# A change to a kernel

A Trainium2 kernel in raw Bass. Each change is traced through the code before it is run; then its result is given, and at the end why.

## The inputs

From the reference program:

~~~python
D_MODEL = 1024
BATCH = 1
SEQ = 512
DEPTH = 1
DEC_BATCH = 1
DEC_SEQ = 64
PAST_LEN = 512
CHUNK = 64
Q_BLOCK = 128
EPS = 1e-6
R_HEADS = 4
R_DK = 128
R_DV = 2 * R_DK
ROPE_BASE = 10000.0
D_HEADS = 4
D_DH = 128
D_DV = 2 * D_DH
R_QK_W = R_HEADS * R_DK
R_V_W = R_HEADS * R_DV
D_QK_W = D_HEADS * 2 * D_DH
D_V_W = D_HEADS * D_DV
SPLITS = (R_QK_W, R_QK_W, R_V_W, R_V_W, D_QK_W, D_QK_W, D_V_W, D_MODEL, D_MODEL)
SPLIT_POINTS = tuple(int(s) for s in np.cumsum(SPLITS)[:-1])
IN_W = int(sum(SPLITS))
N_GROUPS = 4
EXP_PER_GROUP = 4
N_EXPERTS = N_GROUPS * EXP_PER_GROUP
TOP_K = 2
D_FF = 512
kernel_name = "hybrid_retention_diffattn_hmoe_stream_step"
F32 = jnp.float32
_drawn_inputs = setup_inputs
def setup_inputs(seed: int = 0) -> dict:
    key = jax.random.key(seed)
    ks = jax.random.split(key, 32)
    nrm = lambda k, shape, scale: jax.random.normal(k, shape, F32) * scale
    gain = lambda k, shape: 1.0 + 0.02 * jax.random.normal(k, shape, F32)
    L = DEPTH
    return {
        "x_prompt": nrm(ks[0], (BATCH, SEQ, D_MODEL), 1.0),
        "x_sample": nrm(ks[1], (DEC_BATCH, DEC_SEQ, D_MODEL), 1.0),
        "cache_k": nrm(ks[2], (L, DEC_BATCH, PAST_LEN, D_HEADS, 2 * D_DH), 1.0),
        "cache_v": nrm(ks[3], (L, DEC_BATCH, PAST_LEN, D_HEADS, D_DV), 1.0),
        "state_ret": nrm(ks[4], (L, DEC_BATCH, R_HEADS, R_DK, R_DV), 1.0),
        "g_mix": gain(ks[5], (L, D_MODEL)),
        "w_in": nrm(ks[6], (L, D_MODEL, IN_W), D_MODEL ** -0.5),
        "g_q": gain(ks[7], (L, D_DH)),
        "g_k": gain(ks[8], (L, D_DH)),
        "lambda_q1": nrm(ks[9], (L, D_DH), 0.1),
        "lambda_k1": nrm(ks[10], (L, D_DH), 0.1),
        "lambda_q2": nrm(ks[11], (L, D_DH), 0.1),
        "lambda_k2": nrm(ks[12], (L, D_DH), 0.1),
        "g_ret": gain(ks[13], (L, R_DV)),
        "w_ret_o": nrm(ks[14], (L, R_V_W, D_MODEL), R_V_W ** -0.5),
        "g_sub": gain(ks[15], (L, D_DV)),
        "w_diff_o": nrm(ks[16], (L, D_V_W, D_MODEL), D_V_W ** -0.5),
        "w_out": nrm(ks[17], (L, D_MODEL, D_MODEL), D_MODEL ** -0.5),
        "g_ffn": gain(ks[18], (L, D_MODEL)),
        "w_group": nrm(ks[19], (L, D_MODEL, N_GROUPS), D_MODEL ** -0.5),
        "b_group": nrm(ks[20], (L, N_GROUPS), 0.01),
        "w_expert": nrm(ks[21], (L, D_MODEL, N_EXPERTS), D_MODEL ** -0.5),
        "b_expert": nrm(ks[22], (L, N_EXPERTS), 0.01),
        "w_gate": nrm(ks[23], (L, N_EXPERTS, D_MODEL, D_FF), D_MODEL ** -0.5),
        "w_up": nrm(ks[24], (L, N_EXPERTS, D_MODEL, D_FF), D_MODEL ** -0.5),
        "w_down": nrm(ks[25], (L, N_EXPERTS, D_FF, D_MODEL), D_FF ** -0.5),
    }
def setup_inputs(seed=0):
    import zlib
    import numpy as np
    out = dict(_drawn_inputs(seed))
    spreads = {}
    factors = {'g_k': 2.703,
     'g_ret': 2.899,
     'g_sub': 7.526,
     'b_group': 18.273,
     'b_expert': 16.227,
     'g_ffn': 3.097}
    for name, (base, spread) in spreads.items():
        noise = np.random.default_rng([zlib.crc32(name.encode()), seed]).standard_normal(out[name].shape)
        drawn = base * np.exp(spread * noise) if base else spread * noise
        out[name] = __import__('jax').numpy.asarray(drawn.astype(out[name].dtype))
    for name, factor in factors.items():
        out[name] = (out[name] * factor).astype(out[name].dtype)
    return out
~~~

## The kernel

This version passes the check below. Parts that the changes do not touch are left out, as marked.

~~~python
import math
import numpy as np
import concourse.bass as bass
from concourse import mybir
P = 128
D_MODEL = 1024
PROMPT = 512
SAMPLE = 64
PAST = 512
CHUNK = 64
TT = 5
PT = PROMPT // P
ROWS = TT * P
REAL = PROMPT + SAMPLE
EPS = 1e-6
H = 4
DK = 128
DV = 256
IN_W = 8192
KC = D_MODEL // P
COLS = 512
NE, NG, EPG = 16, 4, 4
NR = NG + NE
POOL_SPLITS = 4
SR = 5
D_FF = 512
FK = D_FF // P
BLK = 2048
RAW, SPL = 6, 3
IN_CHUNKS = IN_W // COLS
OUT_CHUNKS = 3 * D_MODEL // COLS
CHUNKS = IN_CHUNKS + OUT_CHUNKS
BPC = D_MODEL * COLS // P // BLK
N0 = CHUNKS * BPC
EB = 6
PASS_BLOCKS = EB * NE
UNITS = H * TT
KEYS = PROMPT + PAST + SAMPLE
SC = DK ** -0.5
NEG = -1e30
HEAD_USES = 7
LAM_INIT = 0.8 - 0.6 * math.exp(0.0)
SINK = ROWS
SECTION = [("k", 4096, 0), ("k", 4608, 512), ("q", 3072, 0), ("q", 3584, 512), ("v", 5120, 0), ("v", 5632, 512),
           ("rq", 0, 0), ("rk", 512, 0), ("rv", 1024, 0), ("rv", 1536, 512), ("rg", 2048, 0), ("rg", 2560, 512),
           ("gr", 6144, 0), ("gr", 6656, 512), ("gd", 7168, 0), ("gd", 7680, 512)]
DVE_CHUNKS = [c for c, (kind, _, _) in enumerate(SECTION) if kind in ("k", "q", "rq", "rk")]
GAMMA = [1.0 - 2.0 ** (-5.0 - h) for h in range(H)]
def shape_constants():
# ... lines 50 to 52 left out
    gen = np.concatenate([np.eye(P), (p[:, None] < p[None, :]), np.ones((P, P)), np.tile(p, (P, 1)),
                          tok + 1, tok < REAL, (SINK + 1 + p)[:, None], np.tile([4, 3, 2, 1], (P, 1)),
                          np.tile(P * np.arange(TT), (P, 1))],
# ... lines 56 to 74 left out
class Steps:
    def __init__(self, eng, sem):
        self.eng, self.sem, self.n, self.base = eng, sem, 0, 0
    def __call__(self, ins):
        self.n += 1
        ins.then_inc(self.sem, 1)
        self.eng.wait_ge(self.sem, self.base + self.n)
def build(nc, a, o):
    f32, f32r, u32, i32 = mybir.dt.float32, mybir.dt.float32r, mybir.dt.uint32, mybir.dt.int32
    bf16 = mybir.dt.bfloat16
    ALU, ACT, AX = mybir.AluOpType, mybir.ActivationFunctionType, mybir.AxisListType
    end = [0]
    def at(name, shape, dt, offset):
        size = (2 if dt == mybir.dt.bfloat16 else 4) * int(np.prod(shape[1:]))
        end[0] = offset + (size + 31) // 32 * 32
        assert end[0] <= nc.sbuf_top, (name, end[0])
        return nc.alloc_sbuf_tensor_at(name, shape, dt, offset=offset)
    def after(name, shape, dt):
        return at(name, shape, dt, end[0])
# ... lines 94 to 96 left out
    BIG = end[0]
# ... lines 98 to 100 left out
    end[0] = BIG + 2 * 4 * KC * ROWS
    gen = after("gen", [P, 4 * P + 3 * TT + 5], f32)
    ident, tri, ones, iota = (gen[:, i * P:(i + 1) * P] for i in range(4))
# ... lines 104 to 109 left out
    GSUB = end[0] - 4 * DV
# ... lines 111 to 114 left out
    end[0] = GSUB + 4 * (DV + 2 * DK)
# ... lines 116 to 120 left out
    REGION = end[0]
    rot = at("rot", [P, 4, TT, DK // 2], f32, REGION)
    stage = after("stage", [P, 3, TT, COLS], f32)
    X_TOK = end[0]
# ... lines 125 to 130 left out
    EARLY = end[0] + 4096
# ... lines 132 to 137 left out
    FREE = end[0]
# ... lines 139 to 145 left out
    V_TOK = end[0]
# ... lines 147 to 159 left out
    ST_OFF = [0, 512, 896, 1152, 1280]
# ... lines 161 to 180 left out
    sel = after("sel", [P, TT, NE], bf16)[:, :, :]
    slot_rhs = after("slot_rhs", [P, TT, NE, SR], bf16)
    slot_tmp = after("slot_tmp", [P, 3, NE], f32)
    slot_w = after("slot_w", [P, NE], f32)
    g_idx = after("g_idx", [P, NE], u32)
    s_idx = after("s_idx", [P, NE], u32)
    g_cur, s_cur = after("g_cur", [P, 1], u32), after("s_cur", [P, 1], u32)
    w_cur = after("w_cur", [P, 1], f32)
    cmax = after("cmax", [P, 8], f32)
    npass = after("npass", [1, 1], i32)
    onehot = after("onehot", [P, 4, TT, P], bf16)
    assert end[0] <= FREE + 20480
    x_hi = at("x_hi", [P, KC, P], f32r, REGION)
    x_lo = after("x_lo", [P, KC, P], f32r)
    a_hi = after("a_hi", [P, FK, P], f32r)
    a_lo = after("a_lo", [P, FK, P], f32r)
    x_exp = after("x_exp", [P, D_MODEL], f32)
    silu = after("silu", [P, D_FF], f32)
    act_t = after("act_t", [P, D_FF], f32)
    y_exp = after("y_exp", [P, D_MODEL], f32)
    w_lo2 = after("w_lo2", [P, SPL, BLK], f32r)
    assert end[0] <= FREE + 9216
    w_hi2 = at("w_hi2", [P, SPL, BLK], f32r, BIG)
    ps = nc.alloc_psum_tensor("ps", [P, 8, COLS], f32)
    psf = ps[:, :, :].rearrange("p b c -> p (b c)")
    def scratch(name, rows, cols):
        return nc.dram_tensor(name, (rows, cols), f32, kind="Internal").ap()
    z = {"q": scratch("z_q", ROWS, D_MODEL), "rq": scratch("z_rq", ROWS, COLS), "rk": scratch("z_rk", ROWS, COLS),
         "rv": scratch("z_rv", ROWS, D_MODEL), "rg": scratch("z_rg", ROWS, D_MODEL),
         "gr": scratch("z_gr", ROWS, D_MODEL), "gd": scratch("z_gd", ROWS, D_MODEL),
         "k": o["k_new"], "v": o["v_new"]}
    h2_dram = scratch("h2_dram", ROWS, D_MODEL)
    y_dram = o["y"]
    def tiles(ap, c0, c1, t0=0, t1=TT):
        return ap[t0 * P:t1 * P, c0:c1].rearrange("(t p) c -> p t c", p=P)
    def sem(name):
        return nc.alloc_semaphore(name)
# ... lines 218 to 242 left out
    p_ready, p_evacuated = sem("p_ready"), sem("p_evacuated")
    h2_ready, wrs_ready, x2_squared = sem("h2_ready"), sem("wrs_ready"), sem("x2_squared")
    y_init, h2_stored, zero_ready = sem("y_init"), sem("h2_stored"), sem("zero_ready")
    logits_ready, route_act, route_dve = sem("logits_ready"), sem("route_act"), sem("route_dve")
    sel_ready, pos_ready, npass_ready = sem("sel_ready"), sem("pos_ready"), sem("npass_ready")
    onehot_ready, onehot_used, lists_ready = sem("onehot_ready"), sem("onehot_used"), sem("lists_ready")
    x_gathered, x_tr, xhi_ready, xlo_ready = sem("x_gathered"), sem("x_tr"), sem("xhi_ready"), sem("xlo_ready")
    silu_ready, act_ready = sem("silu_ready"), sem("act_ready")
    a_tr, ahi_ready, alo_ready = sem("a_tr"), sem("ahi_ready"), sem("alo_ready")
    y_evac, y_scattered, cur_ready = sem("y_evac"), sem("y_scattered"), sem("cur_ready")
    def chunk_block(n):
        c, half = divmod(n, BPC)
        if c < IN_CHUNKS:
            w, c0 = a["w_in"][0], SECTION[c][1]
        else:
            p, j = divmod(c - IN_CHUNKS, 2)
            w, c0 = a[("w_diff_o", "w_ret_o", "w_out")[p]][0], j * COLS
        return w[half * 512:(half + 1) * 512, c0:c0 + COLS].rearrange("(k p) c -> p k c", p=P)
    def raw_view(n, k):
        return raw[:, n % RAW, :].rearrange("p (k c) -> p k c", k=k)
    PASS0 = N0 - 2
    assert PASS0 % RAW == 0 and EB % RAW == 0 and RAW % SPL == 0 and PASS_BLOCKS % RAW == 0
    def number(j, i, q):
        return PASS0 + PASS_BLOCKS * j + EB * i + q
    def hi_of(q):
        return w_hi[:, q % SPL, :] if q % RAW < SPL or q < 0 else w_hi2[:, q % SPL, :]
    def lo_of(q):
        return w_lo[:, q % SPL, :] if q % RAW < SPL or q < 0 else w_lo2[:, q % SPL, :]
    def split_hi(act, j, i, q):
        n = number(j, i, q)
        act.wait_ge(raw_full[q % RAW], 16 * (PASS0 // RAW + NE * j + i + q // RAW + 1))
        if isinstance(n, int) and n < N0 + 4:
            if n >= SPL:
                act.wait_ge(blocks_used, min(n - SPL + 1, N0))
        else:
            act.wait_ge(blocks_used, n - 2 * SPL + 1)
        nc.scalar.copy(hi_of(q), raw[:, q % RAW, :]).then_inc(hi_ready, 1)
    def split_lo(dve, j, i, q):
        dve.wait_ge(hi_ready, number(j, i, q) + 1)
        nc.vector.tensor_tensor(lo_of(q), raw[:, q % RAW, :], hi_of(q).bitcast(f32),
                                ALU.subtract).then_inc(lo_ready, 1)
    def wait_product(eng, ready, chunks_before, c, t):
        if t < TT - 1:
            eng.wait_ge(ready, (TT - 1) * (c - chunks_before) + t + 1)
        else:
            eng.wait_ge(blocks_used, BPC * (c + 1))
    def product(out, s_h, s_l, w_h, w_l, first, last):
        nc.tensor.matmul(out, s_h, w_h, start=first, stop=False)
        nc.tensor.matmul(out, s_l, w_h, start=False, stop=False)
        return nc.tensor.matmul(out, s_h, w_l, start=False, stop=last)
    def mix_uses(g):
        return 2 if g % TT == PT else 1
    def head_transposed(h):
        return HEAD_USES * (h + 1) + sum(mix_uses(g) for g in range(TT * h - 1))
    def unit_transposed(g):
        heads = min((g + 1) // TT, H - 1) + 1
        return HEAD_USES * heads + sum(mix_uses(u) for u in range(g + 1))
    def unit_width(t):
        return (t + 1) * P if t < PT else PAST + SAMPLE
    def scores_view(g):
        t = g % TT
        if t < PT:
            return ps[:, 2 * (g % 2):2 * (g % 2) + 2, 0:unit_width(t)]
        return psf[:, 0:4 * COLS].rearrange("p (m c) -> p m c", m=2)[:, :, 0:unit_width(t)]
# ... lines 307 to 309 left out
    def _(sp):
        sp.dma_start(x_tok[:, 0, :], a["x_prompt"][0, 0:P, :]).then_inc(x_in[0], 16)
        sp.dma_start(gmix[:, :], a["g_mix"][0].partition_broadcast(P)).then_inc(gmix_in, 16)
        sp.dma_start(gen[:, :], a["c_gen"]).then_inc(gen_in, 16)
        for t in range(1, PT):
            sp.dma_start(x_tok[:, t, :], a["x_prompt"][0, t * P:(t + 1) * P, :]).then_inc(x_in[t], 16)
        sp.dma_start(raw_view(0, 4), chunk_block(0)).then_inc(raw_full[0], 16)
        sp.dma_start(x_tok[0:SAMPLE, PT, :], a["x_sample"][0]).then_inc(x_in[PT], 16)
        for n in range(1, N0):
            if n >= RAW:
                sp.wait_ge(lo_ready, n - RAW + 1)
            sp.dma_start(raw_view(n, 4), chunk_block(n)).then_inc(raw_full[n % RAW], 16)
        def expert_loads(base, i, q, kind, part):
            n = base + q
            sp.wait_ge(lo_ready, n - RAW + 1)
            w = a[kind][0]
            if kind == "w_down":
                src = w[bass.ds(i, 1), part * 256:(part + 1) * 256, :].rearrange("e (k p) c -> p (e k) c", p=P)
                dst = raw[:, q % RAW, :].rearrange("p (k c) -> p k c", k=2)
            else:
                src = w[bass.ds(i, 1), part * 512:(part + 1) * 512, :].rearrange("e (k p) c -> p (e k) c", p=P)
                dst = raw[:, q % RAW, :].rearrange("p (k c) -> p k c", k=4)
            sp.dma_start(dst, src).then_inc(raw_full[q % RAW], 16)
        def expert_body(base, i, up_gate=True, down=True):
            if up_gate:
                for q, (kind, part) in enumerate((("w_up", 0), ("w_up", 1), ("w_gate", 0), ("w_gate", 1))):
                    expert_loads(base, i, q, kind, part)
            if down:
                for part in range(2):
                    expert_loads(base, i - 1, 4 + part, "w_down", part)
        def expert_pass(first):
            for q, (kind, part) in enumerate((("w_up", 0), ("w_up", 1), ("w_gate", 0), ("w_gate", 1))):
                expert_loads(first - 2, 0, 2 + q, kind, part)
            with sp.Fori(1, NE) as i:
                expert_body(first - 2 + EB * i, i)
            for part in range(2):
                expert_loads(first - 2 + EB * NE, NE - 1, part, "w_down", part)
        expert_pass(N0)
        sp.wait_ge(npass_ready, 1)
        passes = sp.value_load(npass[0:1, 0:1], min_val=1, max_val=TT)
        with sp.If(passes > 1):
            with sp.Fori(1, passes) as j:
                expert_pass(N0 + PASS_BLOCKS * j)
    def store_states(pool, h):
        pool.wait_ge(state_evacuated, 2 * (h + 1))
        pool.dma_start(o["s_prompt"][h], st_out[:, 0, :]).then_inc(state_stored, 16)
        pool.dma_start(o["s_sample"][h], st_out[:, 1, :]).then_inc(state_stored, 16)
    @block.gpsimd
    def _(pool):
        own = Steps(pool, pool_step)
# ... lines 360 to 368 left out
        def load_keys(h):
            lo, up = h * DV, (h + 1) * DV
            dma(k_tok[:, 0:PT, :], tiles(z["k"], lo, up, 0, PT)).then_inc(kq_in, 16)
            dma(k_tok[0:SAMPLE, PT, :], z["k"][PROMPT:REAL, lo:up]).then_inc(kq_in, 16)
            dma(kc_tok[:, :, :], a["cache_k"][0, 0, :, h, :].rearrange("(t p) c -> p t c", p=P)).then_inc(kq_in, 16)
            dma(q_tok[:, :, :], tiles(z["q"], lo, up)).then_inc(kq_in, 16)
        def load_values(h):
            lo, up = h * DV, (h + 1) * DV
            dma(v_tok[:, h % 2, 0:PT, :], tiles(z["v"], lo, up, 0, PT)).then_inc(v_in[h % 2], 16)
            dma(v_tok[0:SAMPLE, h % 2, PT, :], z["v"][PROMPT:REAL, lo:up]).then_inc(v_in[h % 2], 16)
        def load_cached_values(h):
            dma(vc_tok[:, h % 2, :, :], a["cache_v"][0, 0, :, h, :].rearrange("(t p) c -> p t c", p=P))\
                .then_inc(v_in[h % 2], 16)
        for c, (kind, _, c0) in enumerate(SECTION):
# ... lines 383 to 386 left out
            if kind in "kv":
                dma(tiles(z[kind], c0, c0 + COLS, 0, PT), stage[:, c % 3, 0:PT, :]).then_inc(stage_stored[c % 3], 16)
                dma(z[kind][PROMPT:REAL, c0:c0 + COLS], stage[0:SAMPLE, c % 3, PT, :])\
                    .then_inc(stage_stored[c % 3], 16)
            else:
                dma(tiles(z[kind], c0, c0 + COLS), stage[:, c % 3, :, :]).then_inc(stage_stored[c % 3], 16)
            if c == DVE_CHUNKS[-1] + 1:
                for s in range(3):
# ... lines 395 to 434 left out
        for n, kind in enumerate(("rg", "rg", "gd", "gd", "gr", "gr", "x", "x")):
# ... lines 436 to 447 left out
            else:
                dma(gate[:, n % 2, :, :], tiles(z[kind], c0, c0 + COLS)).then_inc(got, 16)
        pool.wait_ge(zero_ready, 1)
        dma(y_dram[SINK:SINK + P, :], zero_rows[:, :]).then_inc(y_init, 16)
        pool.wait_ge(p_evacuated, TT * OUT_CHUNKS)
        dma(tiles(y_dram, 0, D_MODEL), x2[:, :, :]).then_inc(y_init, 16)
        pool.wait_ge(y_init, 32)
        def pool_split(q):
            pool.wait_ge(hi_ready, PASS0 + q + 1)
            nc.gpsimd.tensor_tensor(lo_of(q), raw[:, q % RAW, :], hi_of(q).bitcast(f32), ALU.subtract)\
                .then_inc(lo_ready, 1)
        pool_split(2)
        pool.wait_ge(h2_ready, TT)
        dma(tiles(h2_dram, 0, D_MODEL), h2[:, :, :]).then_inc(h2_stored, 16)
        pool_split(3)
        pool_split(4)
        pool.wait_ge(h2_stored, 16)
        def gather(i, e):
            own(nc.gpsimd.tensor_copy(g_cur[:, :], g_idx[:, bass.ds(i, 1)]))
            pool.indirect_dma_start(out=x_exp[:, :], out_offset=None, in_=h2_dram,
                                    in_offset=bass.IndirectOffsetOnAxis(ap=g_cur[:, :], axis=0))\
                .then_inc(x_gathered, 16)
        def scatter(i, e):
            own(nc.gpsimd.tensor_copy(s_cur[:, :], s_idx[:, bass.ds(i, 1)]))
            nc.gpsimd.tensor_copy(w_cur[:, :], slot_w[:, bass.ds(i, 1)]).then_inc(cur_ready, 1)
            pool.wait_ge(y_evac, 2 * (e + 1))
            pool.indirect_dma_start(out=y_dram, out_offset=bass.IndirectOffsetOnAxis(ap=s_cur[:, :], axis=0),
                                    in_=y_exp[:, :], in_offset=None, compute_op=ALU.add).then_inc(y_scattered, 16)
            pool.wait_ge(y_scattered, 16 * (e + 1))
        def expert_pass(j):
            e0 = NE * j
            pool.wait_ge(lists_ready, 2 * j + 1)
            gather(0, e0)
            if j == 0:
                pool_split(5)
            pool.wait_ge(x_tr, 2 * (e0 + 1))
            gather(1, e0 + 1)
            pool.wait_ge(lists_ready, 2 * j + 2)
            for i in range(1, NE - 1):
                pool.wait_ge(x_tr, 2 * (e0 + i + 1))
                gather(i + 1, e0 + i + 1)
                if i >= 2:
                    scatter(i - 2, e0 + i - 2)
            scatter(NE - 3, e0 + NE - 3)
            scatter(NE - 2, e0 + NE - 2)
            scatter(NE - 1, e0 + NE - 1)
        expert_pass(0)
        pool.wait_ge(npass_ready, 1)
        passes = pool.value_load(npass[0:1, 0:1], min_val=1, max_val=TT)
        for j in range(1, TT):
            with pool.If(passes > j):
                expert_pass(j)
    @block.scalar
    def _(act):
        own = Steps(act, act_step)
        roots = [0]
        def root():
            roots[0] += 1
            act.wait_ge(ms_ready, roots[0])
            nc.scalar.activation(stat[:, 2, :, :], stat[:, 1, :, :], ACT.Sqrt).then_inc(rms_ready, 1)
        def lower_half(bank):
            nc.scalar.copy(fold[:, :], ps[SAMPLE:P, bank, :]).then_inc(fold_ready, 1)
        def source_hi(s, tiles_=range(TT)):
            for t in tiles_:
                rows = P if t < PT else SAMPLE
                for half in range(2):
                    u = 2 * TT * s + 2 * t + half
                    act.wait_ge(src_transposed, u + 1)
                    nc.scalar.copy(s_hi[:, 4 * half:4 * half + 4, t * P:t * P + rows],
                                   ps[:, 5 + u % 3, :].rearrange("p (k c) -> p k c", k=4)[:, :, 0:rows])\
                        .then_inc(shi_ready, 1)
# ... lines 519 to 533 left out
        for c, (kind, _, _) in enumerate(SECTION):
# ... lines 535 to 538 left out
            for t in range(TT):
                u = TT * c + t
                wait_product(act, z_ready, 0, c, t)
                if t < PT:
                    nc.scalar.activation(stage[:, c % 3, t, :], ps[:, u % 8, :], func,
                                         scale=x_rstd[:, t:t + 1]).then_inc(z_evacuated, 1)
                else:
                    if c:
# ... lines 547 to 549 left out
                    nc.scalar.activation(stage[0:SAMPLE, c % 3, t, :], fold[:, :], func,
                                         scale=x_rstd[0:SAMPLE, t:t + 1]).then_inc(z_evacuated, 1)
            if 2 * c + 4 < N0:
                split_hi(act, 0, 0, 2 * c + 4 - PASS0)
# ... lines 554 to 556 left out
        def evacuate(pairs):
            act.wait_ge(tr_ready, uses[0] + 1)
            for n, (dst, src) in enumerate(pairs):
                ins = nc.scalar.copy(dst, src)
                if n == len(pairs) - 1:
                    ins.then_inc(tr_evacuated, 1)
                else:
                    ins.then_inc(act_step, 1)
                    own.n += 1
            uses[0] += 1
# ... lines 567 to 602 left out
        for h in range(H):
# ... lines 604 to 610 left out
            own.n += 1
            nc.scalar.copy(rqT[:, PROMPT:ROWS], last[:, 0:P]).then_inc(act_step, 1)
            nc.scalar.copy(rkT[:, PROMPT:ROWS], last[:, P:2 * P]).then_inc(rtr_evacuated, 1)
            for t in range(TT):
                u = TT * h + t
# ... lines 616 to 650 left out
        def x_parts(i, e):
            for half in range(2):
                act.wait_ge(x_tr, 2 * e + half + 1)
                nc.scalar.copy(x_hi[:, 4 * half:4 * half + 4, :],
                               ps[:, 5 + half, :].rearrange("p (k c) -> p k c", k=4)).then_inc(xhi_ready, 1)
        def gate_silu(j, i, e):
            act.wait_ge(blocks_used, number(j, i, 4 if not isinstance(i, int) or i > 0 else 6))
            nc.scalar.activation(silu[:, :], ps[:, 0, :], ACT.Silu).then_inc(silu_ready, 1)
        def act_hi(e):
            act.wait_ge(a_tr, e + 1)
            nc.scalar.copy(a_hi[:, :, :], ps[:, 4, :].rearrange("p (k c) -> p k c", k=FK)).then_inc(ahi_ready, 1)
        def weigh(j, step, q_end, e):
            act.wait_ge(blocks_used, number(j, step, q_end))
            act.wait_ge(cur_ready, e + 1)
            for c in range(2):
                nc.scalar.activation(y_exp[:, c * COLS:(c + 1) * COLS], ps[:, 2 + c, :], ACT.Copy,
                                     scale=w_cur[:, 0:1]).then_inc(y_evac, 1)
        def step(j, i, last=False):
            e = NE * j + i
            act_hi(e - 1)
            for q in (6, 7) if last else (6, 7, 8):
                split_hi(act, j, i, q)
            gate_silu(j, i, e)
            if not last:
                x_parts(i + 1, e + 1)
                for q in (9, 10, 11):
                    split_hi(act, j, i, q)
            weigh(j, i, 6, e - 1)
        def expert_pass(j):
            for q in range(3 if isinstance(j, int) else 2, 8):
                split_hi(act, j, 0, q)
            x_parts(0, NE * j)
            for q in (8, 9, 10):
                split_hi(act, j, 0, q)
            gate_silu(j, 0, NE * j)
            x_parts(1, NE * j + 1)
            split_hi(act, j, 0, 11)
            with act.Fori(1, NE - 1) as i:
                step(j, i)
            step(j, NE - 1, last=True)
            act_hi(NE * j + NE - 1)
            weigh(j, NE, 2, NE * j + NE - 1)
        act.wait_ge(logits_ready, TT)
        act.wait_ge(y_init, 32)
        expert_pass(0)
        act.wait_ge(npass_ready, 1)
        passes = act.value_load(npass[0:1, 0:1], min_val=1, max_val=TT)
        with act.If(passes > 1):
# ... lines 699 to 701 left out
    def _(dve):
        own = Steps(dve, dve_step)
        v = nc.vector
        roots = [0]
        def ask_root(src, count):
            roots[0] += 1
            v.tensor_scalar(stat[:, 1, :, :], src, 1.0 / count, EPS, ALU.mult, ALU.add).then_inc(ms_ready, 1)
        def take_root():
            dve.wait_ge(rms_ready, roots[0])
            own(v.reciprocal(stat[:, 3, :, :], stat[:, 2, :, :]))
        def source_lo(s, t):
            for half in range(2):
                u = 2 * TT * s + 2 * t + half
                dve.wait_ge(shi_ready, u + 1)
                ks, rows = slice(4 * half, 4 * half + 4), P if t < PT else SAMPLE
                hi = s_hi[:, ks, t * P:t * P + rows]
                lo = s_lo[:, ks, t * P:t * P + rows] if t < PT else s_hi[:, ks, t * P + rows:t * P + 2 * rows]
                v.tensor_tensor(lo, ps[:, 5 + u % 3, :].rearrange("p (k c) -> p k c", k=4)[:, :, 0:rows],
                                hi.bitcast(f32), ALU.subtract).then_inc(slo_ready, 1)
        def sum_halves(bank, n):
            dve.wait_ge(fold_ready, n + 1)
            return v.tensor_tensor(fold[:, :], ps[0:SAMPLE, bank, :], fold[:, :], ALU.add)
# ... lines 724 to 726 left out
        def gained(t):
            dve.wait_ge(x_in[t], 16)
            if t == PT:
                dve.wait_ge(x_padded, 1)
            if t >= 2:
                dve.wait_ge(src_transposed, 2 * (t - 1))
            v.tensor_tensor(h_tok[:, t % 2, :], x_tok[:, t, :], gmix[:, :], ALU.mult).then_inc(src_ready, 1)
# ... lines 734 to 751 left out
        for c, (kind, _, _) in enumerate(SECTION):
# ... lines 753 to 799 left out
        own(v.tensor_tensor(lam_in[:, 0::2, :], lam_in[:, 0::2, :], lam_in[:, 1::2, :], ALU.mult))
        v.tensor_reduce(lam[:, 0:2], lam_in[:, 0::2, :], AX.X, ALU.add).then_inc(lam_dots, 1)
        dve.wait_ge(lam_exps, 1)
        own(v.tensor_tensor(lam[:, 0:1], lam[:, 2:3], lam[:, 3:4], ALU.subtract))
# ... lines 804 to 830 left out
        def head_norm(dst, t, gain):
            for h in range(H):
                part = dst[:, t, h * DV:(h + 1) * DV]
                ins = v.scalar_tensor_tensor(part, part, stat[:, 3, t, h:h + 1], gain[:, :], ALU.mult, ALU.mult)
                yield ins
        def norm_attention(t):
            for h, ins in enumerate(head_norm(od, t, gsub)):
                if h < H - 1:
                    own.n += 1
                    ins.then_inc(dve_step, 1)
                else:
                    ins.then_inc(src_ready, 1)
# ... lines 843 to 884 left out
        def gate_value(n):
            return 16 * (n // 2 + 1) if n < 6 else 80
# ... lines 887 to 924 left out
        def h2_tile(t):
            v.scalar_tensor_tensor(h2[:, t, :], x2[:, t, :], stat[:, 3, t, 0:1], gffn[:, :],
                                   ALU.mult, ALU.mult).then_inc(h2_ready, 1)
# ... lines 928 to 950 left out
        e_log = logit[:, :, NG:NR].rearrange("p t (g e) -> p t g e", g=NG)
        def wide(ap):
            return ap.to_broadcast([P, TT, 4])
        def first_of(mask, values, top, rank):
            own(v.tensor_tensor(mask, values, wide(top), ALU.is_equal))
            own(v.tensor_tensor(mask, mask, earlier.unsqueeze(1).to_broadcast([P, TT, 4]), ALU.mult))
            own(v.tensor_reduce(rank, mask, AX.X, ALU.max))
            own(v.tensor_tensor(mask, mask, wide(rank), ALU.is_equal))
# ... lines 959 to 972 left out
        e_p, first, second = r4[:, 3], r4[:, 6], r4[:, 7]
# ... lines 974 to 998 left out
        def count_passes():
            for k in range(1, TT):
                own(v.tensor_scalar(cmax[:, k:k + 1], cmax[:, 0:1], float(P * k), None, ALU.is_gt))
            own(v.tensor_reduce(cmax[:, 5:6], cmax[:, 1:TT], AX.X, ALU.add))
            v.tensor_scalar(npass[0:1, 0:1], cmax[0:1, 5:6], 1.0, None, ALU.add).then_inc(npass_ready, 1)
        LIST_STEPS = 10
        def finish_lists(j, e0, e1):
            dve.wait_ge(onehot_used, NE * j + e1)
            got = ps[:, 4 if e0 == 0 else 7, SR * e0:SR * e1].rearrange("p (e k) -> p e k", k=SR)
            row, empty, target = (slot_tmp[:, k, e0:e1] for k in range(3))
            own(v.tensor_reduce(row, got[:, :, 0:2], AX.X, ALU.add))
            own(v.tensor_scalar(g_idx[:, e0:e1], row, -1.0, 0.0, ALU.add, ALU.max))
            own(v.tensor_scalar(empty, row, 0.0, None, ALU.is_equal))
            own(v.scalar_tensor_tensor(target, empty, sink_plus1, row, ALU.mult, ALU.add))
            own(v.tensor_reduce(slot_w[:, e0:e1], got[:, :, 2:SR], AX.X, ALU.add))
            v.tensor_scalar(s_idx[:, e0:e1], target, -1.0, None, ALU.add).then_inc(lists_ready, 1)
        def lists(j):
            if not isinstance(j, int):
                dve.wait_ge(y_scattered, 16 * NE * j)
                own(v.tensor_scalar(posm, posm, -float(P), None, ALU.add))
            for e in range(NE):
                if e >= 4:
                    dve.wait_ge(onehot_used, NE * j + e - 3)
                v.tensor_tensor(onehot[:, e % 4, :, :], iota.unsqueeze(1).to_broadcast([P, TT, P]),
                                posm[:, :, e:e + 1].to_broadcast([P, TT, P]), ALU.is_equal).then_inc(onehot_ready, 1)
                if e in (1, NE - 1):
                    finish_lists(j, 0 if e == 1 else 2, e + 1)
        def x_parts(e):
            for half in range(2):
                dve.wait_ge(xhi_ready, 2 * e + half + 1)
                part = slice(4 * half, 4 * half + 4)
                v.tensor_tensor(x_lo[:, part, :], ps[:, 5 + half, :].rearrange("p (k c) -> p k c", k=4),
                                x_hi[:, part, :].bitcast(f32), ALU.subtract).then_inc(xlo_ready, 1)
        def gated(e):
            dve.wait_ge(silu_ready, e + 1)
            v.tensor_tensor(act_t[:, :], ps[:, 1, :], silu[:, :], ALU.mult).then_inc(act_ready, 1)
        def act_lo(e):
            dve.wait_ge(ahi_ready, e + 1)
            v.tensor_tensor(a_lo[:, :, :], ps[:, 4, :].rearrange("p (k c) -> p k c", k=FK),
                            a_hi[:, :, :].bitcast(f32), ALU.subtract).then_inc(alo_ready, 1)
        def step(j, i, last=False):
            e = NE * j + i
            act_lo(e - 1)
            for q in (6, 7) if last else (6, 7, 8):
                split_lo(dve, j, i, q)
            gated(e)
            if not last:
                x_parts(e + 1)
                for q in (9, 10, 11):
                    split_lo(dve, j, i, q)
        COUNT_STEPS = TT
        before = own.n
        def expert_pass(j):
            if not isinstance(j, int):
                own.base, own.n = (LIST_STEPS + 1) * (j - 1), before + LIST_STEPS + COUNT_STEPS
            lists(j)
            if isinstance(j, int):
                count_passes()
                dve.wait_ge(y_init, 32)
                dve.wait_ge(h2_stored, 16)
            x_parts(NE * j)
            if isinstance(j, int):
                dve.wait_ge(lo_ready, PASS0 + 2 + POOL_SPLITS)
            for q in range(2 + POOL_SPLITS if isinstance(j, int) else 2, 11):
                split_lo(dve, j, 0, q)
            gated(NE * j)
            x_parts(NE * j + 1)
            split_lo(dve, j, 0, 11)
            with dve.Fori(1, NE - 1) as i:
                step(j, i)
            step(j, NE - 1, last=True)
            act_lo(NE * j + NE - 1)
        expert_pass(0)
        assert own.n == before + LIST_STEPS + COUNT_STEPS
        passes = dve.value_load(npass[0:1, 0:1], min_val=1, max_val=TT)
# ... lines 1074 to 1077 left out
    def _(pe):
        mm, transpose = nc.tensor.matmul, nc.tensor.transpose
        def source(s, src, ready, tiles_=range(TT)):
            for t in tiles_:
                ready(t)
                for half in range(2):
                    u = 2 * TT * s + 2 * t + half
                    if u >= 3:
                        pe.wait_ge(slo_ready, u - 2)
                    for k in range(4):
                        col = (4 * half + k) * P
                        last = transpose(ps[:, 5 + u % 3, k * P:(k + 1) * P], src(t)[:, col:col + P], ident)
                    last.then_inc(src_transposed, 1)
# ... lines 1091 to 1114 left out
        def in_free(c, t):
            if TT * c + t >= 8:
                pe.wait_ge(z_evacuated, TT * c + t - 7)
# ... lines 1118 to 1122 left out
        def transposes(parts):
            if uses[0] >= 2:
                pe.wait_ge(tr_evacuated, uses[0] - 1)
            bank = ps[:, 4 + uses[0] % 2, :]
            for out, src in parts:
                rows = src.shape[0]
                last = transpose(out(bank), src, ident[0:rows, 0:rows])
            last.then_inc(tr_ready, 1)
            uses[0] += 1
        def four(tile_of):
            return [(lambda bank, t=t: bank[:, t * P:(t + 1) * P], tile_of(t)) for t in range(PT)]
# ... lines 1134 to 1153 left out
        def transposed_mix(u):
            mixed = prob[:, u % 2, 0, :]
            pe.wait_ge(mix_ready, u + 1)
            n = min(u % TT + 1, PT)
            transposes(four(lambda k: mixed[:, k * P:(k + 1) * P])[0:n])
            if u % TT == PT:
                transposes([(lambda b: b[0:SAMPLE, 0:P], mixed[:, PAST:PAST + SAMPLE])])
            assert uses[0] == unit_transposed(u)
# ... lines 1162 to 1199 left out
        for h in range(H):
# ... lines 1201 to 1213 left out
            for m in range(TT):
# ... lines 1215 to 1218 left out
                mm(ps[0:rows, 2 + u % 2, 0:width], rkT[:, m * P:m * P + rows], rqT[:, m * P:m * P + width],
                   start=True, stop=True).then_inc(s_ready, 1)
            for t in range(TT):
                u = TT * h + t
# ... lines 1223 to 1251 left out
        def out_free(x, t):
            if x:
                pe.wait_ge(p_evacuated, TT * (x - 1) + t + 1)
        for p, src in enumerate((od, ro, md)):
            if p < 2:
                source(1 + p, lambda t: src[:, t, :], lambda t: pe.wait_ge(src_ready, TT * (1 + p) + (t + 1 if p else TT)))
            else:
                source(1 + p, lambda t: src[:, t, :], lambda t: pe.wait_ge(p_evacuated, TT * 3 + t + 1))
            pe.wait_ge(slo_ready, 2 * TT * (2 + p))
            for x in (2 * p, 2 * p + 1):
# ... lines 1262 to 1281 left out
        def lists(j):
            for e in range(NE):
                pe.wait_ge(onehot_ready, NE * j + e + 1)
                for t in range(TT):
                    last = mm(ps[:, 4 if e < 2 else 7, SR * e:SR * (e + 1)], onehot[:, e % 4, t, :], slot_rhs[:, t, e, :],
                              start=t == 0, stop=t == TT - 1)
                last.then_inc(onehot_used, 1)
        def rows_in(e, first=False):
            pe.wait_ge(x_gathered, 16 * (e + 1))
            if not first:
                pe.wait_ge(xlo_ready, 2 * e)
            for half in range(2):
                for k in range(4):
                    col = (4 * half + k) * P
                    last = transpose(ps[:, 5 + half, k * P:(k + 1) * P], x_exp[:, col:col + P], ident)
                last.then_inc(x_tr, 1)
        def up_gate(j, i, e, q0, first=False):
            pe.wait_ge(xlo_ready, 2 * (e + 1))
            if not first:
                pe.wait_ge(act_ready, e)
            for b in range(4):
                q = q0 + b
                pe.wait_ge(lo_ready, number(j, i, q) + 1)
                for kk in range(4):
                    k, cols = 4 * (b % 2) + kk, slice(kk * COLS, (kk + 1) * COLS)
                    last = product(ps[:, 1 - b // 2, :], x_hi[:, k, :], x_lo[:, k, :], hi_of(q)[:, cols],
                                   lo_of(q)[:, cols], k == 0, k == KC - 1)
                last.then_inc(blocks_used, 1)
        def acts_in(e):
            pe.wait_ge(act_ready, e + 1)
            for k in range(FK):
                last = transpose(ps[:, 4, k * P:(k + 1) * P], act_t[:, k * P:(k + 1) * P], ident)
            last.then_inc(a_tr, 1)
        def down(j, i, e, q0, first=False):
            pe.wait_ge(alo_ready, e + 1)
            if not first:
                pe.wait_ge(y_evac, 2 * e)
            for b in range(2):
                q = q0 + b
                pe.wait_ge(lo_ready, number(j, i, q) + 1)
                for kk in range(2):
                    for c in range(2):
                        k, cols = 2 * b + kk, slice((2 * kk + c) * COLS, (2 * kk + c + 1) * COLS)
                        last = product(ps[:, 2 + c, :], a_hi[:, k, :], a_lo[:, k, :], hi_of(q)[:, cols],
                                       lo_of(q)[:, cols], k == 0, k == FK - 1)
                last.then_inc(blocks_used, 1)
        def expert_pass(j):
            e0 = NE * j
            first = isinstance(j, int)
            lists(j)
            rows_in(e0, first)
            up_gate(j, 0, e0, 2, first)
            rows_in(e0 + 1)
            acts_in(e0)
            up_gate(j, 1, e0 + 1, 0)
            rows_in(e0 + 2)
            down(j, 1, e0, 4, first)
            with pe.Fori(2, NE - 1) as i:
                acts_in(e0 + i - 1)
                up_gate(j, i, e0 + i, 0)
                rows_in(e0 + i + 1)
                down(j, i, e0 + i - 1, 4)
            acts_in(e0 + NE - 2)
            up_gate(j, NE - 1, e0 + NE - 1, 0)
            down(j, NE - 1, e0 + NE - 2, 4)
            acts_in(e0 + NE - 1)
            down(j, NE, e0 + NE - 1, 0)
# ... lines 1349 to 1355 left out
def stored(c, s):
    return sum(32 if SECTION[k][0] in ("k", "v") else 16 for k in range(c + 1) if k % 3 == s)
_INS = ["x_prompt", "x_sample", "cache_k", "cache_v", "state_ret", "g_mix", "w_in", "g_q", "g_k", "lambda_q1",
        "lambda_k1", "lambda_q2", "lambda_k2", "g_ret", "w_ret_o", "g_sub", "w_diff_o", "w_out", "g_ffn", "w_group",
        "b_group", "w_expert", "b_expert", "w_gate", "w_up", "w_down"]
_OUTS = {"y": (SINK + P, D_MODEL), "k_new": (REAL, D_MODEL), "v_new": (REAL, D_MODEL),
         "s_prompt": (H, DK, DV), "s_sample": (H, DK, DV)}
def kernel(**inputs):
# ... lines 1364 to 1368 left out
    for name, arr in [(n, inputs[n]) for n in _INS] + list(by_row.items()) + list(shape_constants().items()):
        arr = np.ascontiguousarray(arr)
        arrays[f"in_{name}"] = arr
        ins[name] = nc.dram_tensor(f"in_{name}", arr.shape, mybir.dt.from_np(arr.dtype), kind="ExternalInput").ap()
    outs = {n: nc.dram_tensor(f"out_{n}", s, mybir.dt.float32, kind="ExternalOutput").ap() for n, s in _OUTS.items()}
# ... lines 1374 to 1380 left out
~~~

## The check

Each version is built for the chip and then run in the instruction-level simulator with its race detector on. The run must end, and the outputs must be finite and agree with the reference within bounds. A version can fail by a data race, a semaphore race, a deadlock, NaN or inf, wrong values, a read of memory that it has not written, or a refusal by the build. The simulator fills memory that was never written with NaN and refuses most reads of bytes that still belong to an earlier tile. The race detector takes semaphore waits and drains, with what follows from them, as order. Queue order serves between TensorE's matmuls and transposes, except in the row-tile case below; on another engine it does not order a compute instruction's write after an earlier compute instruction's read, whatever the distance. It also counts as data races, when nothing orders them, two engines on one PSUM bank and 32-partition quadrant, reads included; two matmuls from different row tiles of one tiling mode into one bank and quadrant; and two Pool instructions in which different Q7 cores both read or both write the same 16 partitions, the cores being counted from each operand's start partition. A wait on an engine's compute instruction covers its earlier compute instructions. Most reads of SBUF or PSUM bytes last written under another tensor's name are refused, padding included.

## Change 1, to the kernel above

~~~diff
--- before.py
+++ after.py
@@ -184,8 +184,6 @@
     slot_w = after("slot_w", [P, NE], f32)
     g_idx = after("g_idx", [P, NE], u32)
     s_idx = after("s_idx", [P, NE], u32)
-    g_cur, s_cur = after("g_cur", [P, 1], u32), after("s_cur", [P, 1], u32)
-    w_cur = after("w_cur", [P, 1], f32)
     cmax = after("cmax", [P, 8], f32)
     npass = after("npass", [1, 1], i32)
     onehot = after("onehot", [P, 4, TT, P], bf16)
@@ -194,13 +192,16 @@
     x_lo = after("x_lo", [P, KC, P], f32r)
     a_hi = after("a_hi", [P, FK, P], f32r)
     a_lo = after("a_lo", [P, FK, P], f32r)
-    x_exp = after("x_exp", [P, D_MODEL], f32)
+    x_exp0 = after("x_exp0", [P, D_MODEL], f32)
     silu = after("silu", [P, D_FF], f32)
     act_t = after("act_t", [P, D_FF], f32)
-    y_exp = after("y_exp", [P, D_MODEL], f32)
+    y_exp0 = after("y_exp0", [P, D_MODEL], f32)
     w_lo2 = after("w_lo2", [P, SPL, BLK], f32r)
     assert end[0] <= FREE + 9216
     w_hi2 = at("w_hi2", [P, SPL, BLK], f32r, BIG)
+    x_exp1, y_exp1 = after("x_exp1", [P, D_MODEL], f32), after("y_exp1", [P, D_MODEL], f32)
+    assert end[0] <= BIG + 2 * 4 * KC * ROWS - 4 * COLS - 2048
+    x_exp, y_exp = (x_exp0, x_exp1), (y_exp0, y_exp1)
     ps = nc.alloc_psum_tensor("ps", [P, 8, COLS], f32)
     psf = ps[:, :, :].rearrange("p b c -> p (b c)")
     def scratch(name, rows, cols):
@@ -249,7 +250,7 @@
     x_gathered, x_tr, xhi_ready, xlo_ready = sem("x_gathered"), sem("x_tr"), sem("xhi_ready"), sem("xlo_ready")
     silu_ready, act_ready = sem("silu_ready"), sem("act_ready")
     a_tr, ahi_ready, alo_ready = sem("a_tr"), sem("ahi_ready"), sem("alo_ready")
-    y_evac, y_scattered, cur_ready = sem("y_evac"), sem("y_scattered"), sem("cur_ready")
+    y_evac, y_scattered = sem("y_evac"), sem("y_scattered")
     def chunk_block(n):
         c, half = divmod(n, BPC)
         if c < IN_CHUNKS:
@@ -324,26 +325,21 @@
             sp.wait_ge(lo_ready, n - RAW + 1)
             w = a[kind][0]
             if kind == "w_down":
-                src = w[bass.ds(i, 1), part * 256:(part + 1) * 256, :].rearrange("e (k p) c -> p (e k) c", p=P)
+                src = w[i, part * 256:(part + 1) * 256, :].rearrange("(p k) c -> p k c", p=P)
                 dst = raw[:, q % RAW, :].rearrange("p (k c) -> p k c", k=2)
             else:
-                src = w[bass.ds(i, 1), part * 512:(part + 1) * 512, :].rearrange("e (k p) c -> p (e k) c", p=P)
+                src = w[i, part * 512:(part + 1) * 512, :].rearrange("(p k) c -> p k c", p=P)
                 dst = raw[:, q % RAW, :].rearrange("p (k c) -> p k c", k=4)
             sp.dma_start(dst, src).then_inc(raw_full[q % RAW], 16)
-        def expert_body(base, i, up_gate=True, down=True):
-            if up_gate:
+        def expert_pass(first):
+            base = first - 2
+            for i in range(NE):
                 for q, (kind, part) in enumerate((("w_up", 0), ("w_up", 1), ("w_gate", 0), ("w_gate", 1))):
-                    expert_loads(base, i, q, kind, part)
-            if down:
-                for part in range(2):
-                    expert_loads(base, i - 1, 4 + part, "w_down", part)
-        def expert_pass(first):
-            for q, (kind, part) in enumerate((("w_up", 0), ("w_up", 1), ("w_gate", 0), ("w_gate", 1))):
-                expert_loads(first - 2, 0, 2 + q, kind, part)
-            with sp.Fori(1, NE) as i:
-                expert_body(first - 2 + EB * i, i)
+                    expert_loads(base + EB * i, i, q if i else 2 + q, kind, part)
+                for part in range(2 if i else 0):
+                    expert_loads(base + EB * i, i - 1, 4 + part, "w_down", part)
             for part in range(2):
-                expert_loads(first - 2 + EB * NE, NE - 1, part, "w_down", part)
+                expert_loads(base + EB * NE, NE - 1, part, "w_down", part)
         expert_pass(N0)
         sp.wait_ge(npass_ready, 1)
         passes = sp.value_load(npass[0:1, 0:1], min_val=1, max_val=TT)
@@ -463,34 +459,32 @@
         pool_split(4)
         pool.wait_ge(h2_stored, 16)
         def gather(i, e):
-            own(nc.gpsimd.tensor_copy(g_cur[:, :], g_idx[:, bass.ds(i, 1)]))
-            pool.indirect_dma_start(out=x_exp[:, :], out_offset=None, in_=h2_dram,
-                                    in_offset=bass.IndirectOffsetOnAxis(ap=g_cur[:, :], axis=0))\
+            pool.indirect_dma_start(out=x_exp[i % 2][:, :], out_offset=None, in_=h2_dram,
+                                    in_offset=bass.IndirectOffsetOnAxis(ap=g_idx[:, i:i + 1], axis=0))\
                 .then_inc(x_gathered, 16)
         def scatter(i, e):
-            own(nc.gpsimd.tensor_copy(s_cur[:, :], s_idx[:, bass.ds(i, 1)]))
-            nc.gpsimd.tensor_copy(w_cur[:, :], slot_w[:, bass.ds(i, 1)]).then_inc(cur_ready, 1)
             pool.wait_ge(y_evac, 2 * (e + 1))
-            pool.indirect_dma_start(out=y_dram, out_offset=bass.IndirectOffsetOnAxis(ap=s_cur[:, :], axis=0),
-                                    in_=y_exp[:, :], in_offset=None, compute_op=ALU.add).then_inc(y_scattered, 16)
-            pool.wait_ge(y_scattered, 16 * (e + 1))
+            if e:
+                pool.wait_ge(y_scattered, 16 * e)
+            pool.indirect_dma_start(out=y_dram, out_offset=bass.IndirectOffsetOnAxis(ap=s_idx[:, i:i + 1], axis=0),
+                                    in_=y_exp[i % 2][:, :], in_offset=None, compute_op=ALU.add)\
+                .then_inc(y_scattered, 16)
         def expert_pass(j):
             e0 = NE * j
             pool.wait_ge(lists_ready, 2 * j + 1)
             gather(0, e0)
+            gather(1, e0 + 1)
             if j == 0:
                 pool_split(5)
-            pool.wait_ge(x_tr, 2 * (e0 + 1))
-            gather(1, e0 + 1)
             pool.wait_ge(lists_ready, 2 * j + 2)
-            for i in range(1, NE - 1):
-                pool.wait_ge(x_tr, 2 * (e0 + i + 1))
-                gather(i + 1, e0 + i + 1)
-                if i >= 2:
-                    scatter(i - 2, e0 + i - 2)
-            scatter(NE - 3, e0 + NE - 3)
-            scatter(NE - 2, e0 + NE - 2)
+            for i in range(NE):
+                if i + 2 < NE:
+                    pool.wait_ge(x_tr, 2 * (e0 + i + 1))
+                    gather(i + 2, e0 + i + 2)
+                if i:
+                    scatter(i - 1, e0 + i - 1)
             scatter(NE - 1, e0 + NE - 1)
+            pool.wait_ge(y_scattered, 16 * (e0 + NE))
         expert_pass(0)
         pool.wait_ge(npass_ready, 1)
         passes = pool.value_load(npass[0:1, 0:1], min_val=1, max_val=TT)
@@ -659,12 +653,14 @@
         def act_hi(e):
             act.wait_ge(a_tr, e + 1)
             nc.scalar.copy(a_hi[:, :, :], ps[:, 4, :].rearrange("p (k c) -> p k c", k=FK)).then_inc(ahi_ready, 1)
-        def weigh(j, step, q_end, e):
+        def weigh(j, i, step, q_end):
+            e = NE * j + i
             act.wait_ge(blocks_used, number(j, step, q_end))
-            act.wait_ge(cur_ready, e + 1)
+            if not isinstance(e, int) or e >= 2:
+                act.wait_ge(y_scattered, 16 * (e - 1))
             for c in range(2):
-                nc.scalar.activation(y_exp[:, c * COLS:(c + 1) * COLS], ps[:, 2 + c, :], ACT.Copy,
-                                     scale=w_cur[:, 0:1]).then_inc(y_evac, 1)
+                nc.scalar.activation(y_exp[i % 2][:, c * COLS:(c + 1) * COLS], ps[:, 2 + c, :], ACT.Copy,
+                                     scale=slot_w[:, i:i + 1]).then_inc(y_evac, 1)
         def step(j, i, last=False):
             e = NE * j + i
             act_hi(e - 1)
@@ -675,7 +671,7 @@
                 x_parts(i + 1, e + 1)
                 for q in (9, 10, 11):
                     split_hi(act, j, i, q)
-            weigh(j, i, 6, e - 1)
+            weigh(j, i - 1, i, 6)
         def expert_pass(j):
             for q in range(3 if isinstance(j, int) else 2, 8):
                 split_hi(act, j, 0, q)
@@ -685,11 +681,11 @@
             gate_silu(j, 0, NE * j)
             x_parts(1, NE * j + 1)
             split_hi(act, j, 0, 11)
-            with act.Fori(1, NE - 1) as i:
+            for i in range(1, NE - 1):
                 step(j, i)
             step(j, NE - 1, last=True)
             act_hi(NE * j + NE - 1)
-            weigh(j, NE, 2, NE * j + NE - 1)
+            weigh(j, NE - 1, NE, 2)
         act.wait_ge(logits_ready, TT)
         act.wait_ge(y_init, 32)
         expert_pass(0)
@@ -1064,7 +1060,7 @@
             gated(NE * j)
             x_parts(NE * j + 1)
             split_lo(dve, j, 0, 11)
-            with dve.Fori(1, NE - 1) as i:
+            for i in range(1, NE - 1):
                 step(j, i)
             step(j, NE - 1, last=True)
             act_lo(NE * j + NE - 1)
@@ -1286,14 +1282,14 @@
                     last = mm(ps[:, 4 if e < 2 else 7, SR * e:SR * (e + 1)], onehot[:, e % 4, t, :], slot_rhs[:, t, e, :],
                               start=t == 0, stop=t == TT - 1)
                 last.then_inc(onehot_used, 1)
-        def rows_in(e, first=False):
+        def rows_in(i, e, first=False):
             pe.wait_ge(x_gathered, 16 * (e + 1))
             if not first:
                 pe.wait_ge(xlo_ready, 2 * e)
             for half in range(2):
                 for k in range(4):
-                    col = (4 * half + k) * P
-                    last = transpose(ps[:, 5 + half, k * P:(k + 1) * P], x_exp[:, col:col + P], ident)
+                    rows_of = slice(4 * half * P + k, 4 * (half + 1) * P, 4)
+                    last = transpose(ps[:, 5 + half, k * P:(k + 1) * P], x_exp[i % 2][:, rows_of], ident)
                 last.then_inc(x_tr, 1)
         def up_gate(j, i, e, q0, first=False):
             pe.wait_ge(xlo_ready, 2 * (e + 1))
@@ -1310,7 +1306,8 @@
         def acts_in(e):
             pe.wait_ge(act_ready, e + 1)
             for k in range(FK):
-                last = transpose(ps[:, 4, k * P:(k + 1) * P], act_t[:, k * P:(k + 1) * P], ident)
+                rows_of = slice(2 * P * (k // 2) + k % 2, 2 * P * (k // 2 + 1), 2)
+                last = transpose(ps[:, 4, k * P:(k + 1) * P], act_t[:, rows_of], ident)
             last.then_inc(a_tr, 1)
         def down(j, i, e, q0, first=False):
             pe.wait_ge(alo_ready, e + 1)
@@ -1329,17 +1326,17 @@
             e0 = NE * j
             first = isinstance(j, int)
             lists(j)
-            rows_in(e0, first)
+            rows_in(0, e0, first)
             up_gate(j, 0, e0, 2, first)
-            rows_in(e0 + 1)
+            rows_in(1, e0 + 1)
             acts_in(e0)
             up_gate(j, 1, e0 + 1, 0)
-            rows_in(e0 + 2)
+            rows_in(2, e0 + 2)
             down(j, 1, e0, 4, first)
-            with pe.Fori(2, NE - 1) as i:
+            for i in range(2, NE - 1):
                 acts_in(e0 + i - 1)
                 up_gate(j, i, e0 + i, 0)
-                rows_in(e0 + i + 1)
+                rows_in(i + 1, e0 + i + 1)
                 down(j, i, e0 + i - 1, 4)
             acts_in(e0 + NE - 2)
             up_gate(j, NE - 1, e0 + NE - 1, 0)
~~~

### Trace

**Step 1, the hunks in order.**
- Allocation: `g_cur`, `s_cur`, `w_cur` go. `x_exp`, `y_exp` become pairs. The second of each follows `w_hi2` in BIG.
- Semaphores: `cur_ready` goes.
- SP loads: `expert_loads` uses integer `i` and `"(p k) c -> p k c"`. The expert loop is unrolled.
- Pool `gather`/`scatter`: offsets come straight from `g_idx`, `s_idx`. Buffers are chosen by `i % 2`. The wait on `y_scattered` moves before the scatter.
- Pool `expert_pass`: gathers 0 and 1 are issued together, later ones two ahead, with a final `y_scattered` wait.
- ACT `weigh`: scale from `slot_w`, new `y_scattered` wait, parity buffer. The loop is unrolled.
- DVE: the loop is unrolled.
- PE: `rows_in` takes `i` and a step of 4, `acts_in` a step of 2. The loop is unrolled.

**Step 2, space.** `w_hi2` is 3 * 2048 * 4 = 24576 bytes. The two new buffers add 4096 each, so `end[0]` = BIG + 32768. The bound is 40960 - 2048 - 2048 = 36864 past BIG, so the assert holds. Removing three 32-byte slots only lowers the list region. The names at BIG (lines 98 to 100) are left out. What can be seen is that `gather(1)` waits for `lists_ready`, produced after routing, which follows the logits and hence the output products. Each new buffer is written in full, `x_exp1` by the gather and `y_exp1` by two activations of 512 columns, before it is read.

**Step 3, do the weight rows still match the activations?** For up and gate, partition p of piece kk holds row 512*part + 4p + kk. The transpose takes `slice(4 * half * P + k, 4 * (half + 1) * P, 4)`. For half 0, k 3 that is 3, 7, ..., 511, 128 columns. For half 1, k 0 it is 512, ..., 1020. Product index `4 * (b % 2) + kk` pairs them exactly. For down, piece kk holds row 256*part + 2p + kk. `acts_in` with k = 3 takes 257, 259, ..., 511, again 128 columns, and meets `k = 2 * b + kk`. The contraction is only permuted. The operands are fp32 in SBUF with a step along the partition, and the output stays in one bank.

**Step 4, SP numbering.** For i = 0 the slots are 2 to 5 with n = base + 2 to base + 5. For i = 1 they are 0 to 3 for expert 1, then 4 and 5 for expert 0's down. For i = 15 the same pattern gives down of 14. The tail is q 0, 1 at base + 96. That is the old sequence and the old `raw_full` counts.

**Step 5, is `slot_w` ready for ACT without `cur_ready`?** DVE writes `slot_w[:, 0:2]` before its first `lists_ready`. Pool waits for that before `gather(0)`, PE waits for a gather, and ACT waits for `blocks_used` from that PE work. For column 2, `gather(2)` stands after `pool.wait_ge(lists_ready, 2 * j + 2)`, and its product follows. Rewriting in pass j is behind `dve.wait_ge(y_scattered, 16 * NE * j)`, reached only after all `y_evac`. The data path is ordered as long as each gather's completion is truly what PE sees, which step 7 takes up.

**Step 6, the scatter side.** `scatter(0)` has no earlier `y_scattered` wait and brings the count to 16. `scatter(1)` does `wait_ge(y_scattered, 16)`, `scatter(2)` waits for 32, and `scatter(15)` for 240. So one scatter is in flight at a time, and the accumulates into `y_dram` stay apart. ACT's `weigh` for e = 2 waits for 16, meaning scatter 0 has finished reading `y_exp0`. For e = 3 it waits for 32. Scatter e - 1 is issued only after 16 * (e - 1) is complete, so no later increment can meet the ACT wait. This semaphore is clean.

**Step 7, can the same be said of `x_gathered`?** Pool now runs `gather(0, e0)` then `gather(1, e0 + 1)` with nothing between them. Both end in `.then_inc(x_gathered, 16)`. In the old code `pool.wait_ge(x_tr, 2 * (e0 + 1))` stood between, and `x_tr` comes from PE after it has waited for gather 0. That wait is gone.

PE's first `rows_in(0, e0, first)` does `pe.wait_ge(x_gathered, 16 * (e + 1))`, that is 16. Two DMAs are outstanding on this semaphore, with a possible total of 32. The Trainium skill's DMA page states that two DMAs through the same engine and queue are not ordered, and that when two in flight share a semaphore, the later one's early completions can fill the count for the earlier. So 16 can be made of increments of gather 1 as well as gather 0. The wait then does not show that `x_exp0` has landed.

Does any other line separate them? `pool_split(5)` comes after both gathers. `lists_ready` is a DVE count and says nothing of gather 0. PE waits for nothing else tied to that buffer: with `first` set, even `xlo_ready` is skipped.

**Step 8, middle and last trips.** At Pool i = 0, `wait_ge(x_tr, 2)` shows gather 0 read, then `gather(2)` is issued while gather 1 may be in flight. PE's wait for 32 before `rows_in(1)` can be met by 16 from gather 0 plus parts of gathers 1 and 2. At i = 7, `x_tr >= 16` covers rows 0 to 7, and gather 9 is issued while gather 8 may be running, with PE's wait for 144 exposed. At i = 13, gather 15 meets gather 14 likewise. The fault recurs throughout the pass.

**Step 9, deadlock.** `gather(2)` needs `x_tr` 2, which needs only gather 0. `scatter(0)` follows `gather(3)`, which needs `x_tr` 4 from `rows_in(1)`. PE reaches `down` of expert 0 after `rows_in(2)`. `gather(4)` follows `scatter(0)`, whose `y_evac` 2 depends on that down, which precedes `rows_in(4)`. `weigh` of 2 needs only scatter 0. No cycle appears.

**Step 10, buffer reuse.** `gather(2)` overwrites `x_exp0` after `x_tr >= 2`, both halves of row set 0. `gather(3)` waits for `x_tr` 4. Next pass, `gather(0)` is far behind the last reads. Reuse closes on those waits.

**Step 11, weighing.** The layout permutation, the space, the scatter chain and the scale operand hold up. The shared `x_gathered` does not: two gathers increment it with no order, and a PE wait at the intermediate value can be met by either. This is present in the structure at the first expert, whatever the timing. An unordered read of `x_exp0` is its data-side consequence, but the ambiguous wait is the more direct fault. The forecast is a semaphore race at PE's wait for `x_gathered` 16.

Verdict before the run: it fails with a semaphore race (chance of passing: 7 in 100).

### Result

The version failed with a semaphore race.

~~~text
SemaphoreRace: PE (I-10032) waits for semaphore $187 x_gathered >= 16, which can be met by Pool (I-992) (incremented it to 16) and also by Pool (I-995) (incremented it to 32): on hardware the wait may pass after either.
~~~

## Trying a fix

Step 7 found this fault: Pool I-992 is `gather(0, e0)`, I-995 is `gather(1, e0 + 1)`, and PE I-10032 is the `x_gathered` wait for 16 in `rows_in`. Step 8's later pairs share it. Each parity buffer needs its own semaphore and count.

~~~diff
--- before.py
+++ after.py
@@ -248,5 +248,6 @@
     sel_ready, pos_ready, npass_ready = sem("sel_ready"), sem("pos_ready"), sem("npass_ready")
     onehot_ready, onehot_used, lists_ready = sem("onehot_ready"), sem("onehot_used"), sem("lists_ready")
-    x_gathered, x_tr, xhi_ready, xlo_ready = sem("x_gathered"), sem("x_tr"), sem("xhi_ready"), sem("xlo_ready")
+    x_gathered = (sem("x_gathered0"), sem("x_gathered1"))
+    x_tr, xhi_ready, xlo_ready = sem("x_tr"), sem("xhi_ready"), sem("xlo_ready")
     silu_ready, act_ready = sem("silu_ready"), sem("act_ready")
     a_tr, ahi_ready, alo_ready = sem("a_tr"), sem("ahi_ready"), sem("alo_ready")
@@ -462,5 +463,5 @@
             pool.indirect_dma_start(out=x_exp[i % 2][:, :], out_offset=None, in_=h2_dram,
                                     in_offset=bass.IndirectOffsetOnAxis(ap=g_idx[:, i:i + 1], axis=0))\
-                .then_inc(x_gathered, 16)
+                .then_inc(x_gathered[i % 2], 16)
         def scatter(i, e):
             pool.wait_ge(y_evac, 2 * (e + 1))
@@ -1284,5 +1285,5 @@
                 last.then_inc(onehot_used, 1)
         def rows_in(i, e, first=False):
-            pe.wait_ge(x_gathered, 16 * (e + 1))
+            pe.wait_ge(x_gathered[i % 2], 8 * (e - i % 2 + 2))
             if not first:
                 pe.wait_ge(xlo_ready, 2 * e)
~~~

Gathers 0 and 1 now count apart. Gather i + 2 reuses a semaphore only after `x_tr` shows PE past its wait for gather i. The count gives 16, 16, 32, 32 and, at e = 16, 144: eight earlier gathers plus one. The extra semaphore replaces the removed `cur_ready`. Remaining risks are a left-out use of `x_gathered`, the column-slice offsets, and left-out tenants of BIG; the visible chains otherwise close. Chance of passing: 87 in 100.

The patched version passed the check.

The check passes with the two semaphores, so no fault it detects remains in the simulated run; the patched version was not run on a chip. The result does not show whether a second pass ran, so the count of 144 rests on the code. The patch cures the fault: both buffers and the early gather stay, and no wait is added. The change's other hunks passed together, none alone.

## Why change 1 failed

A wait on an intermediate value proves that a DMA has landed only if every increment that the wait does not count is ordered after the wait, or after the increments that it counts. The increment of gather 1 was ordered after neither. The message reports that ambiguity, and the Trainium skill's DMA page supports the rule: two DMAs on one semaphore can fill the count early. Before the change, `pool.wait_ge(x_tr, 2 * (e0 + 1))` kept gather 1 behind PE's wait for gather 0. A chip could transpose an incomplete `x_exp0` (not run).

The trace in hindsight. The trace's verdict was right, and step 7 decided it.

Step 9 overstates twice, without changing its conclusion. "needs only gather 0" is false: PE reaches `rows_in` after `lists(j)`, whose waits run to `onehot_ready` 16. "needs only scatter 0" is false: `weigh` also waits for `blocks_used`.

Step 10 closes the next pass with "far behind" and names no line; `pool.wait_ge(y_evac, 2 * (e + 1))` in the last scatter already closes it, and `pool.wait_ge(y_scattered, 16 * (e0 + NE))` follows. These lines also keep the next pass's gathers behind PE's last waits on both new semaphores. Step 2 leaned on left-out lines about BIG. The patched version keeps those hunks and passed with space, weight permutation, scatter chain and the direct `slot_w` operand in place, though none was tested alone.

To carry over. When a change lets a second DMA be issued before the first is waited for, check that they do not share a completion semaphore on which a wait uses the intermediate value. A second buffer with a single semaphore leaves that wait ambiguous when both DMAs can be in flight; `y_scattered` stays clean because each scatter waits for the one before.
